# A change to a kernel

A Trainium2 kernel in raw Bass. Each change is traced through the code before it is run; then its result is given, and at the end why.

## The inputs

From the reference program:

~~~python
D_MODEL = 1024
BATCH = 1
SEQ = 256
DEPTH = 1
DEC_BATCH = 8
DEC_SEQ = 4
PAST_LEN = 2048
PAGE_SIZE = 128
POOL_WINDOWS = (2, 4, 8, 16)
POOL_GROUPS = len(POOL_WINDOWS)
POOL_GROUP_DIM = 128
POOL_DIM = POOL_GROUPS * POOL_GROUP_DIM
POOL_BUF = max(POOL_WINDOWS) - 1
N_HEADS = 8
HEAD_DK = 128
HEAD_DV = 128
QK_DIM = N_HEADS * HEAD_DK
V_DIM = N_HEADS * HEAD_DV
CONV_WIDTH = 4
CONV_DIM = 2 * QK_DIM + V_DIM
DELTA_CHUNK = 64
N_GROUPS = 4
EXPERTS_PER_GROUP = 8
N_EXPERTS = N_GROUPS * EXPERTS_PER_GROUP
TOP_K = 2
D_EXPERT = 256
IN_DIM = POOL_DIM + CONV_DIM + 2 * N_HEADS + V_DIM + 2 * D_MODEL
SPLITS = [int(s) for s in np.cumsum([POOL_DIM, CONV_DIM, N_HEADS, N_HEADS, V_DIM, D_MODEL])]
EPS = 1e-6
kernel_name = 'hybrid_pool_gdn_hmoe_step'
_drawn_inputs = setup_inputs
def setup_inputs(seed: int = 0) -> dict:
    key = jax.random.key(seed)
    ks = jax.random.split(key, 28)
    f32 = jnp.float32
    L = DEPTH
    def nrm(k, shape, scale):
        return jax.random.normal(k, shape, f32) * scale
    dt = jax.random.uniform(ks[11], (L, N_HEADS), f32, 0.001, 0.1)
    return {
        'x_prompt': nrm(ks[0], (BATCH, SEQ, D_MODEL), 1.0),
        'x_sample': nrm(ks[1], (DEC_BATCH, DEC_SEQ, D_MODEL), 1.0),
        'cache_pool': nrm(ks[2], (L, DEC_BATCH, POOL_BUF, POOL_DIM), 1.0),
        'cache_conv': nrm(ks[3], (L, DEC_BATCH, CONV_WIDTH - 1, CONV_DIM), 1.0),
        'state_delta': nrm(ks[4], (L, DEC_BATCH, N_HEADS, HEAD_DK, HEAD_DV), 0.3),
        'norm1_w': 1.0 + nrm(ks[5], (L, D_MODEL), 0.02),
        'w_in': nrm(ks[6], (L, D_MODEL, IN_DIM), D_MODEL ** -0.5),
        'w_pool': nrm(ks[7], (L, POOL_GROUPS, POOL_GROUP_DIM, POOL_GROUP_DIM), POOL_GROUP_DIM ** -0.5),
        'pool_scale': 1.0 + nrm(ks[8], (L, POOL_DIM), 0.1),
        'w_conv': nrm(ks[9], (L, CONV_WIDTH, CONV_DIM), CONV_WIDTH ** -0.5),
        'a_log': jnp.log(jax.random.uniform(ks[10], (L, N_HEADS), f32, 1.0, 16.0)),
        'dt_bias': jnp.log(jnp.expm1(dt)),
        'o_norm_w': 1.0 + nrm(ks[12], (L, HEAD_DV), 0.02),
        'w_branch_pool': nrm(ks[13], (L, POOL_DIM, D_MODEL), POOL_DIM ** -0.5),
        'w_branch_delta': nrm(ks[14], (L, V_DIM, D_MODEL), V_DIM ** -0.5),
        'w_out': nrm(ks[15], (L, D_MODEL, D_MODEL), D_MODEL ** -0.5),
        'norm2_w': 1.0 + nrm(ks[16], (L, D_MODEL), 0.02),
        'w_router_group': nrm(ks[17], (L, D_MODEL, N_GROUPS), D_MODEL ** -0.5),
        'b_router_group': nrm(ks[18], (L, N_GROUPS), 0.01),
        'w_router_expert': nrm(ks[19], (L, D_MODEL, N_GROUPS, EXPERTS_PER_GROUP), D_MODEL ** -0.5),
        'b_router_expert': nrm(ks[20], (L, N_GROUPS, EXPERTS_PER_GROUP), 0.01),
        'w_gate': nrm(ks[21], (L, N_EXPERTS, D_MODEL, D_EXPERT), D_MODEL ** -0.5),
        'w_up': nrm(ks[22], (L, N_EXPERTS, D_MODEL, D_EXPERT), D_MODEL ** -0.5),
        'w_down': nrm(ks[23], (L, N_EXPERTS, D_EXPERT, D_MODEL), D_EXPERT ** -0.5),
        'final_norm_w': 1.0 + nrm(ks[24], (D_MODEL,), 0.02),
    }
def setup_inputs(seed=0):
    import zlib
    import numpy as np
    out = dict(_drawn_inputs(seed))
    spreads = {}
    factors = {'b_router_expert': 5.374, 'final_norm_w': 2.856}
    for name, (base, spread) in spreads.items():
        noise = np.random.default_rng([zlib.crc32(name.encode()), seed]).standard_normal(out[name].shape)
        drawn = base * np.exp(spread * noise) if base else spread * noise
        out[name] = __import__('jax').numpy.asarray(drawn.astype(out[name].dtype))
    for name, factor in factors.items():
        out[name] = (out[name] * factor).astype(out[name].dtype)
    return out
~~~

## The kernel

This version passes the check below. Parts that the changes do not touch are left out, as marked.

~~~python
from contextlib import ExitStack
import concourse.bass as bass
from concourse import mybir
F32 = mybir.dt.float32
I32 = mybir.dt.int32
U32 = mybir.dt.uint32
ALU = mybir.AluOpType
ACT = mybir.ActivationFunctionType
AX = mybir.AxisListType
P = 128
D = 1024
KD = D // P
TP = 256
BD, TD = 8, 4
TS = BD * TD
T = TP + TS
TILES = [P, P, TS]
NT = len(TILES)
H = 8
DK = 128
NG = 4
PBUF = 15
CW = 4
NQKV = 3 * H
POOL_C, QKV_C = 0, NG * P
AB_C = QKV_C + NQKV * P
Z_C = AB_C + 2 * H
GATE_C = Z_C + H * P
NE, NGR, EPG = 32, 4, 8
FE = 256
QE = 4
CAP = P // QE
# ... lines 33 to 39 stand in the diff
EPS = 1e-6
SLOT = 8 * 256
RA = 6
PROJ = ([QKV_C + P * c for c in range(NQKV)] + [POOL_C + P * g for g in range(NG)]
        + [Z_C + P * h for h in range(H)] + [GATE_C + P * m for m in range(2 * KD)])
N_V, N_POOL, N_Z, N_GATE, N_PROJ = 2 * H, NQKV, NQKV + NG, NQKV + NG + H, len(PROJ)
IN_ITEMS = N_PROJ // 2
BP_ITEMS, BD_ITEMS, WO_ITEMS = 2, 4, 4
A_ITEMS = IN_ITEMS + BP_ITEMS + BD_ITEMS + WO_ITEMS
FAST = range(1, NQKV // 2)
SQUARES_AT = (2, 4, 7, 8)
HT, HK = T // 2, KD // 2
P1, P6, P5, P7, P2, P3, P4 = range(1, 8)
SUM2, SUM4, SUM7, SUM5, SUM6 = range(1, 6)
SLOT_OF = [i % 4 if i < NQKV // 2 else i % RA for i in range(A_ITEMS)]
def loads_in(s, upto=A_ITEMS):
    return sum(1 for i in range(upto) if SLOT_OF[i] == s)
def sums_slot(i):
    return 4 + i % 2
def reader_ahead(i, s):
    users = [j for j in range(i) if SLOT_OF[j] == s or (j in FAST and sums_slot(j) == s)]
    return max(users, default=None)
# ... lines 62 to 75 left out
TILE, HALF = 32, P // 2
# ... lines 77 to 98 left out
ORDER = (2, 0, 1)
LOGIT_BANK, RANK_BANK = {2: 6, 0: 7, 1: 6}, {2: 6, 0: 7, 1: 7}
PIECES = [(0, 0), (1, 0), (0, 1), (1, 1), (2, None)]
NY = len(PIECES)
LAST_PIECES = [(t, c) for half in range(2) for c in (2 * half, 2 * half + 1) for t in range(2)] + [(2, None)]
LAST_BACK = (0, 1, 4, 7)
PEEL = 2
FIRST_TURNS, TURN = 1 + NT + 2 * NT, 2 * NT + 1 + NT
def hybrid_step(nc, x_prompt, x_sample, cache_pool, cache_conv, state_delta, norm1_w, w_in, w_pool,
# ... lines 108 to 123 left out
    with ExitStack() as ctx:
# ... lines 125 to 129 left out
        arena = sb("arena", [P, ARENA])
# ... lines 131 to 140 left out
        X = low.take(2 * H * P)
# ... lines 142 to 150 left out
        St = X[:, 2 * 4 * P:2 * H * P].rearrange("p (h v) -> p h v", h=H)
# ... lines 152 to 169 left out
        at = T * 9 + 4 * 32
# ... lines 171 to 196 left out
        ident, ones, triU = [arena[:, kept_at + P * i:kept_at + P * i + P] for i in range(3)]
# ... lines 198 to 213 left out
        zb = X.rearrange("p (g r n) -> p g r n", g=SET, r=2)
# ... lines 215 to 219 left out
        Xc, Yt = by_tile(X[:, 0:2 * H * TILE], TILE), by_tile(X[:, 6 * H * TILE:8 * H * TILE], TILE)
        half = by_tile(X[:, 2 * H * TILE:6 * H * TILE], HALF)
# ... lines 222 to 225 left out
        sc = sb("sc", [P, 768])
        scat = [0]
        def scal(*dims):
            n = 1
            for d in dims:
                n *= d
            v = sc[:, scat[0]:scat[0] + n]
            scat[0] += n
            assert scat[0] <= 768
            if len(dims) == 2:
                v = v.rearrange("p (a b) -> p a b", a=dims[0])
            return v
        ss1, rs1 = scal(NT), scal(NT)
        ab = scal(NT, 2 * H)
        beta, g_ = scal(NT, H), scal(NT, H)
        t1, t2, t3, t4 = scal(NT, H), scal(NT, H), scal(NT, H), scal(NT, H)
        Gc, Gl = scal(NT, H), scal(NT, H)
        rqk = scal(NT, 2 * H)
        rq, rk = rqk[:, :, 0:H], rqk[:, :, H:2 * H]
        brk, nber, kds, eGl = scal(NT, H), scal(NT, H), scal(NT, H), scal(NT, H)
        nGc = scal(NT, H)
        eGd = scal(H, BD)
        NQ = 7
        qsrc, q4 = scal(NQ * H).rearrange("p (n h) -> p n h", n=NQ), scal(NQ * 2).rearrange("p (n j) -> p n j", n=NQ)
# ... lines 250 to 255 stand in the diff
        U4 = sb("U4", [TS, TS])
        B4 = sb("B4", [TS, TS])
        S4 = sb("S4", [TS, TS])
        qk_at = base_b + KD * T
        b = Cut(qk_at)
        x2 = b.take(2 * D).rearrange("p (n d) -> p n d", n=2)
        x2s = b.take(D // 4)
        slots.append(b.take(SLOT))
        n2_room = b.take(SLOT)
        n2b, n2bs = n2_room[:, 0:D], n2_room[:, D:D + D // 4]
        assert b.at <= qk_at + NQKV * T
        slots.extend(b.take(SLOT) for _ in range(3))
        G = b.take(NT * P).rearrange("p (n s) -> p n s", n=NT)
        back = b.take(T)
        assert b.at <= work0 and len(slots) == N_SLOTS
        x2p = b.take(2 * D).rearrange("p (n k q) -> p n k q", n=2, k=KD)
        x2d = b.take(D // 4).rearrange("p (k q) -> p k q", k=KD)
        h2T = b.take(KD * T).rearrange("p (k t) -> p k t", k=KD)
        xgT_room = b.take(KD * P)
        xgT = xgT_room.rearrange("p (k t) -> p k t", k=KD)
        actT = b.take(FE).rearrange("p (c t) -> p c t", c=2)
        assert b.at <= b_end, (b.at, b_end)
        slots.append(h2T.rearrange("p k t -> p (k t)")[:, 0:SLOT])
        slots.append(b.take(SLOT))
        slots.append(n2_room)
        slots.append(arena[:, base_b:base_b + SLOT])
        slots.append(b.take(SLOT))
        assert b.at <= kept_at, (b.at, kept_at)
        sg = arena[:, base_b + SLOT:base_b + SLOT + FE]
        assert base_b + SLOT + FE <= qk_at
        act_ = h2T.rearrange("p k t -> p (k t)")[:, SLOT:SLOT + FE]
        fnb, fnbs = slots[SPARES[1]][:, 0:D], slots[SPARES[1]][:, D:D + D // 4]
        fn_row = slots[SPARES[2]][0:1, 0:D]
        wr_room = sb("wr", [P, KD * RW])
        wr = wr_room[:, :].rearrange("p (k n) -> p k n", k=KD)
        rb_ = sb("rb_", [P, RW])
        late_room = sb("late_room", [P, NT * 264 + 3 * P])
        r = late_room[:, 0:NT * 264].rearrange("p (t n) -> p t n", t=NT)
        mi = sb("mi", [P, NT, 16], U32)
        e0 = sb("e0", [P, NE])
        over = sb("over", [P, ROUNDS])
        more_i = sb("more_i", [P, 1], I32)
        strU, column_no, same_tok = [late_room[:, NT * 264 + P * i:NT * 264 + P * i + P] for i in range(3)]
        Gw = [late_room[:, P * i:P * i + P] for i in (4, 5)] + [wr_room[:, 0:P]]
        second = [wr_room[:, P:2 * P], strU, triU]
        dn_home = (late_room[:, 0:D // 2], sc[:, 256:256 + D // 2])
        def dn(at, n):
            half = at * 2 // D
            return dn_home[half][:, at - D // 2 * half:at - D // 2 * half + n]
        kept = sb("kept", [P, 3 * 2 * NT])
        w12, cf, cc = [kept[:, 2 * NT * i:2 * NT * i + 2 * NT].rearrange("p (t k) -> p t k", t=NT) for i in range(3)]
        place = sb("place", [P, 1])
        homes = [Sd[:, 0], Sd[:, 1], rows_d, rbd_room, late_room[:, 0:BD * P]] + [stage[:, BD * P * i:BD * P * i + BD * P] for i in range(3)]
        state = [v if i < 2 else (v.rearrange("p r h i -> p (r h i)") if i == 2 else v).rearrange("p (b v) -> p b v", b=BD)
                 for i, v in enumerate(homes)]
        rcat = [0]
        def rcut(*dims):
            n = 1
            for d in dims:
                n *= d
            v = r[:, :, rcat[0]:rcat[0] + n]
            rcat[0] += n
            assert rcat[0] <= r.shape[2]
            return v.rearrange("p t (a b) -> p t a b", a=dims[0]) if len(dims) == 2 else v
        lg, mxg, mxe, pen = rcut(RW), rcut(8), rcut(8), rcut(NGR)
# ... lines 321 to 327 stand in the diff
        tail_mid = sb_small[:, 5:7]
        def last_place(t, c):
            return x2s if t == 2 else x2[:, t, 256 * c:256 * c + 256]
        class Sems(dict):
            def __missing__(self, n):
                self[n] = sem(n)
                return self[n]
        S = Sems()
        ring_in = [sem(f"ring_in{i}") for i in range(N_SLOTS + 1)] + [S["x_in1"], S["x_in2"], sem("ring_in_base"), S["sd_out"]]
        def item_read(i):
            if i < IN_ITEMS:
                return S["proj"], product(i, P4) if i in FAST else chunk(2 * i + 1)
            i -= IN_ITEMS
            if i < BP_ITEMS:
                return S["bp_pe"], 4 * (i + 1)
            i -= BP_ITEMS
            if i < BD_ITEMS:
                return S["bd_pe"], delta_product(i, P4)
            return S["wo_pe"], len(WO_STEPS)
        free = [0] * N_PROJ
        for n in range(N_PROJ):
            free[n] = (free[n - 1] if n else 0) + (1 if n // 2 in FAST else 2 if n < N_POOL else 3 if n < N_Z else 1)
# ... lines 350 to 353 left out
        def added(i, k):
            return NT + len((SUM2, SUM4, SUM7, SUM5, SUM6)) * FAST.index(i) + k
        def weights_summed(i, k):
            return 1 + 4 * FAST.index(i) + k
# ... lines 358 to 387 left out
        def _(sp):
# ... lines 389 to 393 left out
            def diagonal_blocks():
# ... lines 395 to 407 left out
                sp.dma_start(X[:, 0:2 * H * TILE], x_image).then_inc(S["diag"], 16)
# ... lines 409 to 443 left out
            for i in range(A_ITEMS):
# ... lines 445 to 474 left out
                if i == RA + 15:
                    sp.wait_ge(S["memsets"], 1)
                    sp.dma_start(x_image, X[:, 0:2 * H * TILE]).then_inc(S["diag"], 16)
# ... lines 478 to 487 left out
                if i in STORE_AT:
                    store_states(STORE_AT.index(i))
# ... lines 490 to 521 left out
            part_load(1, w_up, QE + 1, SPARES[1])
            sp.wait_ge(S["bd_dve"], KD + 1)
            part_load(1, w_down, QE, EARLY_DOWN)
            for e, s in enumerate(ODD_GATES):
                sp.wait_ge(S["wo_pe"], WO_STEPS.index((1, WO_SLOTS.index(s))) + 1)
                part_load(1, w_gate, QE + e, s)
            part_load(1, w_up, QE + 3, SPARES[3])
            sp.wait_ge(S["xp_pool"], len(WO_STEPS))
            part_load(1, w_up, QE + 2, SPARES[2])
            sp.wait_ge(S["lgt"], NT)
            part_load(1, w_up, QE, SPARES[0])
            def pair_loads(i, ahead):
                first, then = (i % (QUADS // 2)) * (2 * QE), (ahead % (QUADS // 2)) * (2 * QE)
                gates(2 * i + 2, then, 0)
                if isinstance(i, int) and i == 0:
                    downs(1, first + QE)
                    ups(2, then)
                    gates(3, then + QE, 1)
                else:
                    ups(2 * i + 1, first + QE)
                    downs(2 * i + 1, first + QE)
                    gates(2 * i + 3, then + QE, 1)
# ... lines 544 to 550 left out
            last = ((end - 1) % (QUADS // 2)) * (2 * QE) + QE
# ... lines 552 to 567 left out
        def _(pool):
            chain = [0]
            def link(ins):
                chain[0] += 1
                ins.then_inc(S["pool_chain"], 1)
                pool.wait_ge(S["pool_chain"], chain[0])
            def fill(view, parts, pattern, base, mult, op, keep=1.0, other=0.0):
                link(nc.gpsimd.memset(view, keep))
                link(nc.gpsimd.affine_select(out=view, in_=view, compare_op=op, fill=other, base=base,
                                             pattern=pattern, channel_multiplier=mult))
            link(nc.gpsimd.memset(ident, 1.0))
            link(nc.gpsimd.memset(ones, 1.0))
            nc.gpsimd.affine_select(out=ident, in_=ident, compare_op=ALU.is_equal, fill=0.0, base=0,
                                    pattern=[[1, P]], channel_multiplier=-1).then_inc(S["masks"], 1)
            fill(triU, P, [[1, P]], 0, -1, ALU.is_ge)
            fill(above, P, [[1, P]], 0, -1, ALU.is_ge, 0.0, NEVER)
            for u in (U4, B4, S4):
                link(nc.gpsimd.memset(u[:, :], 1.0))
                v = u[:, :].rearrange("p (b t) -> p b t", t=TD)
                link(nc.gpsimd.affine_select(out=v, in_=v, compare_op=ALU.is_ge, fill=0.0, base=0,
                                             pattern=[[-TD, BD], [0, TD]], channel_multiplier=1))
                link(nc.gpsimd.affine_select(out=v, in_=v, compare_op=ALU.is_ge, fill=0.0, base=TD - 1,
                                             pattern=[[TD, BD], [0, TD]], channel_multiplier=-1))
            for u, b0 in ((U4, 0), (S4, -1)):
                link(nc.gpsimd.affine_select(out=u[:, :], in_=u[:, :], compare_op=ALU.is_ge, fill=0.0, base=b0,
                                             pattern=[[1, TS]], channel_multiplier=-1))
            link(nc.gpsimd.memset(lower, 1.0))
            link(nc.gpsimd.memset(lower[:, TILE // 2:TILE], 0.0))
            for q in range(7, 0, -1):
                v = lower[:, 0:TILE // 2]
                link(nc.gpsimd.affine_select(out=v, in_=v, compare_op=ALU.is_ge, fill=float(q % 2 == 0), base=-16 * q,
                                             pattern=[[0, TILE // 2]], channel_multiplier=1))
            link(nc.gpsimd.memset(bmask, 1.0))
            link(nc.gpsimd.affine_select(out=bmask, in_=bmask, compare_op=ALU.is_ge, fill=0.0, base=0,
                                         pattern=[[-TD, BD]], channel_multiplier=1))
            link(nc.gpsimd.affine_select(out=bmask, in_=bmask, compare_op=ALU.is_ge, fill=0.0, base=TD - 1,
                                         pattern=[[TD, BD]], channel_multiplier=-1))
            link(nc.gpsimd.memset(one_of_32, 0.0))
            link(nc.gpsimd.affine_select(out=one_of_32, in_=one_of_32, compare_op=ALU.not_equal, fill=1.0, base=0,
                                         pattern=[[1, 4], [-1, 32]], channel_multiplier=0))
            link(nc.gpsimd.memset(eye4, 0.0))
            for q in range(P // TS):
                link(nc.gpsimd.affine_select(out=eye4, in_=eye4, compare_op=ALU.not_equal, fill=1.0, base=-TS * q,
                                             pattern=[[-1, TS]], channel_multiplier=1))
            link(nc.gpsimd.iota(invc, pattern=[[1, 16]], base=1, channel_multiplier=0,
                                allow_small_or_imprecise_dtypes=True))
            link(nc.gpsimd.iota(e0[:, :], pattern=[[1, NE]], base=0, channel_multiplier=0,
                                allow_small_or_imprecise_dtypes=True))
            link(nc.gpsimd.iota(over[:, :], pattern=[[CAP, ROUNDS]], base=0, channel_multiplier=0,
                                allow_small_or_imprecise_dtypes=True))
            nc.gpsimd.iota(place[:, :], pattern=[[1, 1]], base=0, channel_multiplier=1,
                           allow_small_or_imprecise_dtypes=True).then_inc(S["masks"], 1)
# ... lines 620 to 676 left out
            nc.gpsimd.memset(X, 0.0).then_inc(S["memsets"], 1)
# ... lines 678 to 681 left out
            nc.gpsimd.affine_select(out=xd, in_=xd, compare_op=ALU.not_equal, fill=1.0, base=0,
                                    pattern=[[1, 16], [-1, 16]], channel_multiplier=0).then_inc(S["memsets"], 1)
# ... lines 684 to 709 left out
            nc.gpsimd.memset(X[:, 2 * H * TILE:6 * H * TILE], 0.0).then_inc(S["memsets"], 1)
            pool.wait_ge(S["sub_done"], 1)
            for h in range(H):
                nc.gpsimd.tensor_tensor(state[h], state[h], eGd[:, h, :].unsqueeze(2).to_broadcast([P, BD, P]),
                                        ALU.mult).then_inc(S["sd_mul"], 1)
            def sum_delta_weights(j):
                item = IN_ITEMS + BP_ITEMS + j
                w = slots[SLOT_OF[item]].rearrange("p (k n) -> p k n", k=KD)
                a11, a12, a21, a22 = w[:, 0:HK, 0:P], w[:, HK:KD, 0:P], w[:, 0:HK, P:2 * P], w[:, HK:KD, P:2 * P]
                s1, s2, s3, s4 = [delta_sums(j)[:, i] for i in range(4)]
                pool.wait_ge(ring_in[SLOT_OF[item]], 16 * loads_in(SLOT_OF[item], item + 1))
                if j >= 2:
                    pool.wait_ge(S["bd_pe"], delta_product(j - 2, P4))
                nc.gpsimd.tensor_tensor(s1, a21, a22, ALU.add).then_inc(S["cols"], 1)
                pool.wait_ge(S["cols"], delta_summed(j, 1))
                nc.gpsimd.tensor_tensor(s2, s1, a11, ALU.subtract).then_inc(S["cols"], 1)
                nc.gpsimd.tensor_tensor(s3, a11, a21, ALU.subtract).then_inc(S["cols"], 1)
                pool.wait_ge(S["cols"], delta_summed(j, 2))
                nc.gpsimd.tensor_tensor(s4, a12, s2, ALU.subtract).then_inc(S["cols"], 1)
            pool.wait_ge(S["y_pe"], 3)
            pool.wait_ge(S["merge"], N_MERGE)
            sum_delta_weights(0)
# ... lines 732 to 737 stand in the diff
                link(nc.gpsimd.affine_select(out=same_tok[:, :], in_=same_tok[:, :], compare_op=ALU.not_equal, fill=1.0,
                                             base=shift, pattern=[[-1, P]], channel_multiplier=1))
            pool.wait_ge(S["misc_in"], 16 * 5)
            link(nc.gpsimd.memset(wr[:, :, NGR:8], 0.0))
            nc.gpsimd.memset(rb_[:, NGR:8], LOW).then_inc(S["cols"], 1)
            for j in range(1, BD_ITEMS):
                sum_delta_weights(j)
            pool.wait_ge(S["y_done"], N_Y)
            pool.wait_ge(S["nb_in"], 16 * 5)
            for n, (t, j) in enumerate(WO_STEPS):
                pool.wait_ge(S["wo_dve"], n + 1)
                if t == 2:
                    nc.gpsimd.tensor_tensor(x2d, x2s.rearrange("p (q k) -> p k q", k=KD), n2bs.rearrange("p (q k) -> p k q", k=KD),
                                            ALU.mult).then_inc(S["xp_pool"], 1)
                else:
                    cols = slice(256 * j, 256 * j + 256)
                    nc.gpsimd.tensor_tensor(x2p[:, t, :, TS * j:TS * j + TS], x2[:, t, cols].rearrange("p (q k) -> p k q", k=KD),
                                            n2b[:, cols].rearrange("p (q k) -> p k q", k=KD), ALU.mult).then_inc(S["xp_pool"], 1)
            pool.wait_ge(S["xp"], NT + 3)
            for t in range(2):
                pool.wait_ge(S["wo_sq"], len(WO_STEPS) + t + 1)
# ... lines 759 to 761 left out
        def _(act):
            chain = [0]
            def link(ins):
                chain[0] += 1
                ins.then_inc(S["act_chain"], 1)
                act.wait_ge(S["act_chain"], chain[0])
# ... lines 768 to 777 left out
            def x_root(t):
                act.wait_ge(S["sums"], ORDER.index(t) + 1)
# ... lines 780 to 992 left out
            def step_square(n):
# ... lines 994 to 996 left out
                nc.scalar.activation(xgT_room[:, 256 * (n % 4):256 * (n % 4) + 256], src, ACT.Square,
# ... lines 998 to 1007 left out
            def root(t):
                act.wait_ge(S["z_dve"], 2 * ORDER.index(t) + 1)
                nc.scalar.activation(rs1[:, t:t + 1], rs1[:, t:t + 1], ACT.Sqrt).then_inc(S["z_root"], 1)
            def scale_rows(t):
                act.wait_ge(S["z_dve"], 2 * ORDER.index(t) + 2)
# ... lines 1013 to 1108 left out
            before = end * (2 * NY) - NY
            def square(to, src, room, added):
                act.wait_ge(S["m_yadd"], before + added)
# ... lines 1112 to 1119 left out
            for t in range(2):
                square(lead[:, t:t + 1], x2[:, t, 0:512], xgT_room[:, 512 * t:512 * t + 512], 3 + t)
            act.wait_ge(S["m_dn1"], end * 2 + 1)
            nc.scalar.activation(dn(768, 256), ps[3][:, 0:256], ACT.Copy).then_inc(S["m_dnA"], 1)
            for j in range(4, 8):
                t, c = LAST_PIECES[j]
                act.wait_ge(S["wo_sq"], len(WO_STEPS) + 2)
                square((tail_mid if c == 2 else tail_sq)[:, t:t + 1], last_place(t, c),
                       xgT_room[:, 256 * (j - 4):256 * (j - 4) + 256], j + 1)
# ... lines 1129 to 1140 left out
        def _(pe):
# ... lines 1142 to 1145 left out
            def warm(n):
                for _ in range(n):
                    last = mm(ps[5][:, T:T + P], ones, ident, start=True, stop=True)
# ... lines 1149 to 1154 left out
            def scale_rows_out(t):
                m = TILES[t]
                pe.wait_ge(S["xn"], ORDER.index(t) + 2)
                mm(ps[t][:, T:T + m], ones[0:m, :], rs_diag[0:m, t, 0:m], start=True, stop=True).then_inc(S["x_t"], 1)
# ... lines 1159 to 1183 left out
            def block_product(to, left, right, first=True):
                for k in range(HK):
                    last = mm(to[:, 0:HT], left[:, k, :], right[:, k, :], start=(first and k == 0), stop=(k == HK - 1),
                              skip_group_check=True)
# ... lines 1188 to 1259 left out
            def decay_sums():
                bank = ps[7][:, T:T + 192]
                pe.wait_ge(S["g_done"], 1)
                for t in range(2):
                    mm(bank[:, 64 + 8 * t:72 + 8 * t], triU, g_[:, t], start=False, stop=True, skip_group_check=True)
                    mm(bank[:, 96 + 8 * t:104 + 8 * t], ones, g_[:, t], start=False, stop=True, skip_group_check=True)
                mm(bank[0:TS, 80:88], U4[:, :], g_[0:TS, 2], start=False, stop=True, skip_group_check=True)
                mm(bank[0:TS, 112:120], B4[:, :], g_[0:TS, 2], start=False, stop=True, skip_group_check=True)
                mm(bank[:, 128:192], ones[0:TS, :], gbd[0:TS].rearrange("p h b -> p (h b)"),
                   start=False, stop=True, skip_group_check=True).then_inc(S["pe_G"], 1)
            def nothing():
                pass
            for i in FAST:
# ... lines 1273 to 1280 left out
                if i in SQUARES_AT:
                    squares(SQUARES_AT.index(i))
# ... lines 1283 to 1326 left out
            def sample_rows():
                pe.wait_ge(S["decrb"], 3)
                pe.wait_ge(S["wp_ev"], NG)
                for g, own in enumerate(QUAD):
                    mm(ps[7][own, 0:6 * TS], ones[0:TS, 0:TS], rbd[:, g].rearrange("p r j i -> p (r j i)"), start=True, stop=True)
# ... lines 1332 to 1543 left out
            early, late = range(NG // 2), range(NG // 2, NG)
# ... lines 1545 to 1549 left out
            branch_pool(0, late)
# ... lines 1551 to 1555 left out
            branch_pool(1, late)
# ... lines 1557 to 1571 left out
            branch_pool(4, late)
# ... lines 1573 to 1578 left out
            def delta_block(bank, left, right, first=True):
                for k in range(HK):
                    last = mm(bank[:, 0:HT], left[:, k, :], right[:, k, :], start=(first and k == 0), stop=(k == HK - 1),
                              skip_group_check=True)
# ... lines 1583 to 1613 left out
            def wo_half(n, ks):
                t, j = WO_STEPS[n]
                bank = ps[4 + n % 2]
                for k in ks:
                    if n == 0:
                        pe.wait_ge(S["bd_dve"], k + 1)
                    if t == 2:
                        for q in range(WO_ITEMS):
                            w = slots[SLOT_OF[A_ITEMS - WO_ITEMS + q]].rearrange("p (k n) -> p k n", k=KD)
                            last = mm(bank[TS * q:TS * q + TS, 0:256], merged[:, k, TP:T], w[:, k, :],
                                      start=(k == 0), stop=(k == KD - 1))
                    else:
                        w = slots[SLOT_OF[A_ITEMS - WO_ITEMS + j]].rearrange("p (k n) -> p k n", k=KD)
                        last = mm(bank[:, 0:256], merged[:, k, P * t:P * t + P], w[:, k, :],
# ... lines 1628 to 1635 left out
                    src = x2s[:, P * c:P * c + P] if t == 2 else x2[:, t, 256 * j + P * c:256 * j + P * c + P]
                    last = flip(ps[2 + n % 2][:, P * c:P * c + P], src, P)
                last.then_inc(S["h2_t"], 1)
            def step_logits(n):
                t, j = WO_STEPS[n]
                if n <= LAST_STEP - 1:
                    pe.wait_ge(S["h2_ev"], n + 1)
                else:
                    pe.wait_ge(S["h2_last"], 1)
                if n == 0:
                    pe.wait_ge(S["bd_dve"], KD + 1)
                chunks = range(KD) if t == 2 else (2 * j, 2 * j + 1)
                for k in chunks:
                    for own in ([slice(TS * g, TS * g + TS) for g in range(4)] if t == 2 else [slice(0, P)]):
                        last = mm(ps[LOGIT_BANK[t]][own, 0:RW], h2T[:, k, P * t:P * t + TILES[t]], wr[:, k, :],
                                  start=(k == 0), stop=(k == KD - 1))
                if chunks[-1] == KD - 1:
                    last.then_inc(S["lgt"], 1)
            def step_rank(t, earlier, own):
                bank = ps[RANK_BANK[t]]
                before = ORDER[:ORDER.index(t)]
# ... lines 1657 to 1669 stand in the diff
                    to = ps[k // 4][:, P * (k % 4):P * (k % 4) + P]
                    if t == 2:
                        for g in range(4):
                            own = slice(TS * g, TS * g + TS)
                            ins = mm(to[own, :], x2d[own, k, :], G[own, 2, :],
                                     start=(first and k % 4 == 0), stop=(last_tile and k % 4 == 3), skip_group_check=True)
                    else:
                        ins = mm(to, x2p[:, t, k, :], G[:, t, :],
                                 start=(first and k % 4 == 0), stop=(last_tile and k % 4 == 3), skip_group_check=True)
                    if last_tile and k % 4 == 3:
                        ins.then_inc(S[f"m_g{k // 4}"], 1)
            def sample_squares(n):
                if n == 1:
                    pe.wait_ge(S["wo_sq"], 1)
                else:
                    pe.wait_ge(S["wo_sq"], len(WO_STEPS) + len(LAST_PIECES) - 2)
                mm(ps[7][:, 0:1], same_tok[:, :], oss[:, 2, 0:1] if n == 1 else tail_sq[:, 2:3],
                   start=True, stop=True).then_inc(S["ssq_pe"], 1)
            for n in range(len(WO_STEPS)):
                if n == 0:
                    for j in range(WO_ITEMS):
# ... lines 1691 to 1702 left out
                if n == 6:
                    pe.wait_ge(S["seating"], 2)
# ... lines 1705 to 1711 left out
            pe.wait_ge(S["seating"], 4)
# ... lines 1713 to 1724 left out
            def rank_totals():
                for s in ORDER:
                    m = TILES[s]
                    last = mm(ps[6][:, 0:NE], ones[0:m, :], picks[0:m, s, :], start=(s == ORDER[0]), stop=(s == ORDER[-1]))
# ... lines 1729 to 1732 left out
            def loaded(table, i, u):
                n = i + 1 if table in (EVEN_GATES, ODD_GATES) else 2 * i + u + 1
                for s in table:
                    base = loads_in(s) if s < RA else 0
# ... lines 1737 to 1742 left out
                    if (s in UPS or s == DOWNS[0]) and not (isinstance(n, int) and n == 1):
                        base -= 1
                    pe.wait_ge(ring_in[s], (n + base) * 16)
            def products(i, u, table, to):
                w = [slots[s].rearrange("p (k n) -> p k n", k=KD) for s in table]
                for k in range(KD):
                    if table in (EVEN_GATES, ODD_GATES) and k == 4:
                        pe.wait_ge(S["m_xg1"], 2 * i + u + 1)
                    for e in range(QE):
                        last = mm(to[CAP * e:CAP * e + CAP, 0:FE], xgT[:, k, CAP * e:CAP * e + CAP], w[e][:, k, :],
# ... lines 1753 to 1776 left out
            def final_weights():
                pe.wait_ge(S["nb_in"], 16 * 6)
                pe.wait_ge(S["m_sg"], 2 * PEEL)
                for c in range(2):
                    for at in (0, 256):
                        last = mm(ps[c][:, at:at + 256], ones[0:1, :], fn_row[:, 512 * c + at:512 * c + at + 256],
                                  start=True, stop=True)
                    last.then_inc(S["lgt"], 1)
                for g in range(4):
                    last = mm(ps[2][TS * g:TS * g + TS, FE:2 * FE], ones[0:1, 0:TS], fn_row[:, 256 * g:256 * g + 256],
# ... lines 1787 to 1794 left out
            def down_half(u, table, half):
                for c in range(2):
                    for e in range(QE):
                        w = slots[table[e]].rearrange("p (c n) -> p c n", c=2)
                        last = mm(ps[5 + half][CAP * e:CAP * e + CAP, :], actT[:, c, CAP * e:CAP * e + CAP],
                                  w[:, c, 512 * half:512 * half + 512], start=(c == 0), stop=(c == 1))
                last.then_inc(S[f"m_dn{half}"], 1)
            def way_back(q, u, pieces):
                for j in pieces:
                    t, half = PIECES[j]
                    bank = ps[4 if (NY * u + j) % 2 else 7]
# ... lines 1806 to 1811 left out
                    if t == 2:
                        for g in range(4):
                            last = mm(bank[TS * g:TS * g + TS, 0:256], back[:, TP:T], dn(256 * g, 256),
                                      start=True, stop=True)
                    else:
                        last = mm(bank[:, :], back[:, P * t:P * t + P], dn(512 * half, 512),
                                  start=True, stop=True)
                    last.then_inc(S["m_y"], 1)
            def last_down(half, part, c):
                bank = ps[((5, 2), (6, 3))[half][part]]
                at = 512 * half + 256 * part
                for e in range(QE):
                    w = slots[LAST_DOWNS[e]].rearrange("p (c n) -> p c n", c=2)
                    last = mm(bank[CAP * e:CAP * e + CAP, 0:256], actT[:, c, CAP * e:CAP * e + CAP],
                              w[:, c, at:at + 256], start=(c == 0), stop=(c == 1))
                return last
            def last_back(q, pieces):
                for j in pieces:
                    t, c = LAST_PIECES[j]
                    bank = ps[LAST_BACK[j % 4]]
                    if j >= 4:
                        pe.wait_ge(S["m_yadd"], (q + 1) * NY + (j - 3))
                    if t == 2:
                        for g in range(4):
                            last = mm(bank[TS * g:TS * g + TS, 0:256], back[:, TP:T], dn(256 * g, 256),
                                      start=True, stop=True)
                    else:
                        last = mm(bank[:, 0:256], back[:, P * t:P * t + P], dn(256 * c, 256),
# ... lines 1840 to 1870 left out
            def last_pair(i):
# ... lines 1872 to 1891 left out
                pe.wait_ge(S["last_in0"], 16 * QE)
# ... lines 1893 to 1897 left out
                pe.wait_ge(S["last_in1"], 16 * QE)
# ... lines 1899 to 1905 left out
                pe.wait_ge(S["ab_in"], 16 * (3 + QE))
# ... lines 1907 to 1924 left out
        def _(dve):
            V = nc.vector
            chain = [0]
            def link(ins):
                chain[0] += 1
                ins.then_inc(S["dve_chain"], 1)
                dve.wait_ge(S["dve_chain"], chain[0])
            def last_as(ins, s, v):
                ins.then_inc(S[s], 1)
                dve.wait_ge(S[s], v)
            def spread(v, m, n):
                return v.unsqueeze(2).to_broadcast([m, v.shape[1], n])
            last_as(V.memset(sc[:, :], 1.0), "xn", 1)
            def x_mean(t):
                m = TILES[t]
                dve.wait_ge(S["sq_sum"], ORDER.index(t) + 1)
                V.tensor_scalar(rs1[0:m, t:t + 1], ss1[0:m, t:t + 1], 1.0 / D, EPS, ALU.mult, ALU.add).then_inc(S["sums"], 1)
            def x_scale(t):
                m = TILES[t]
                dve.wait_ge(S["root_tap"], ORDER.index(t) + 1)
                link(V.reciprocal(rs1[0:m, t:t + 1], rs1[0:m, t:t + 1]))
                V.tensor_scalar(rs_diag[0:m, t, 0:m], ident[0:m, 0:m], rs1[0:m, t:t + 1], None, ALU.mult).then_inc(S["xn"], 1)
            def x_scale_rows(t):
                dve.wait_ge(S["x_t"], ORDER.index(t) + 1)
# ... lines 1949 to 1959 left out
            last_as(V.tensor_copy(smallT[:, 0:117], ps[7][:, T:T + 117]), "small_ev", 1)
# ... lines 1961 to 1980 left out
            def conv(n, first, last=CW - 1):
# ... lines 1982 to 1984 left out
                for j in range(first, last + 1):
                    ins = V.scalar_tensor_tensor(c, e[:, j:j + NACC], smallT[:, NQKV * j + n:NQKV * j + n + 1], c,
# ... lines 1987 to 1991 left out
            def later_tokens(n, src, bank):
                e = E[n % 3]
                dve.wait_ge(S["raw_cp"], n - 2)
                V.tensor_tensor(e[:, CW - 1 + HT:CE], src[:, 0:TP - HT], bank[:, 0:TP - HT], ALU.add)
                return V.tensor_tensor(e[:, CE:EW].rearrange("p (b r) -> p b r", b=BD)[:, :, CW - 1:],
                                       src[:, TP - HT:HT].rearrange("p (b t) -> p b t", b=BD),
                                       bank[:, TP - HT:HT].rearrange("p (b t) -> p b t", b=BD), ALU.add)
# ... lines 1999 to 2056 left out
            def decays_in():
                bank = ps[7][:, T:T + 192]
                dve.wait_ge(S["pe_G"], 1)
                dve.wait_ge(S["g_done"], 1)
                for t, m in enumerate(TILES):
                    link(V.tensor_copy(Gc[0:m, t, :], bank[0:m, 64 + 8 * t:72 + 8 * t]))
                    link(V.tensor_copy(Gl[0:m, t, :], bank[0:m, 96 + 8 * t:104 + 8 * t]))
            def decays_end():
                bank = ps[7][:, T:T + 192]
                link(V.tensor_copy(eGd, bank[:, 128:192].rearrange("p (h b) -> p h b", h=H)))
# ... lines 2067 to 2070 left out
            def squares_by_token():
                dve.wait_ge(S["ssd"], 5)
                for t, m in enumerate(TILES):
# ... lines 2074 to 2076 left out
                    link(V.tensor_scalar(q, by_head[:, 0:2, :], float(DK), EPS * DK, ALU.mult, ALU.add))
# ... lines 2078 to 2136 left out
            def window(g):
# ... lines 2138 to 2152 left out
                last_as(V.scalar_tensor_tensor(pooled[:, g, TP:T].rearrange("p (b t) -> p b t", b=BD), new(src), 1.0 / w,
# ... lines 2154 to 2163 left out
            def prep(h):
# ... lines 2165 to 2173 left out
                for c in range(2):
                    for j, (to, by) in enumerate(((aqT, Dt[:, P * c:P * c + P]), (AT, AT[:, 2 * h + c, :]))):
                        ins = V.scalar_tensor_tensor(to[:, 2 * h + c, :], products[:, TP * c + P * j:TP * c + P * j + P],
# ... lines 2177 to 2211 left out
            def sample_values():
# ... lines 2213 to 2217 left out
                last_as(V.tensor_copy(vnq, quads(ps[7][:, 0:2 * P])), "decdve", 8)
# ... lines 2219 to 2253 left out
            for i in range(1, 16):
# ... lines 2255 to 2257 left out
                ins = V.tensor_reduce(xd[:, i, 0:i], pr, AX.X, ALU.add)
# ... lines 2259 to 2262 left out
            def tiles_flipped():
                dve.wait_ge(S["diag"], 16 * 19)
                V.transpose(XTc.rearrange("p g c -> p (g c)"), X[:, 0:2 * H * TILE]).then_inc(S["xt_ev"], 1)
# ... lines 2266 to 2300 left out
            def scan_r(n):
# ... lines 2302 to 2305 left out
                ins = V.tensor_tensor(by_head(R4), by_head(ps[2][:, :]), spread(beta[:, c, own], P, P), ALU.mult)
                if c == 1:
                    link(ins)
                    dve.wait_ge(S["ks_pe"], hg + 1)
                    for i in range(SET):
                        at = slice(P * i, P * i + P)
                        ins = V.scalar_tensor_tensor(R4[:, at], ps[0][:, at], nber[:, c, SET * hg + i:SET * hg + i + 1], R4[:, at],
# ... lines 2313 to 2320 left out
            def scan_s(n):
# ... lines 2322 to 2325 left out
                else:
                    for i in range(SET):
                        h = SET * hg + i
                        ins = V.scalar_tensor_tensor(St[:, h, :], St[:, h, :], eGl[:, 1, h:h + 1], ps[6][:, P * i:P * i + P],
# ... lines 2330 to 2357 left out
                V.scalar_tensor_tensor(v, src, smallT[:, 108:109], v, ALU.mult, ALU.mult).then_inc(S["y_done"], 1)
# ... lines 2359 to 2401 left out
            V.tensor_tensor(zsum[:, 0], b12, b11, ALU.subtract).then_inc(S["y_done"], 1)
            V.tensor_tensor(zsum[:, 2], b22, b12, ALU.subtract).then_inc(S["y_done"], 1)
            branch_pool(6)
            dve.wait_ge(S["y_done"], N_Y + 1)
            V.tensor_tensor(zsum[:, 1], b22, zsum[:, 0], ALU.subtract).then_inc(S["y_done"], 1)
            branch_pool(7)
            dve.wait_ge(S["y_done"], N_Y + 3)
            V.tensor_tensor(zsum[:, 3], b21, zsum[:, 1], ALU.subtract).then_inc(S["y_done"], 1)
# ... lines 2410 to 2446 left out
            def row_scale(t):
# ... lines 2448 to 2454 left out
                dve.wait_ge(S["z_root"], ORDER.index(t) + 1)
                V.reciprocal(rs1[:, t:t + 1], rs1[:, t:t + 1]).then_inc(S["z_dve"], 1)
                dve.wait_ge(S["z_dve"], 2 * ORDER.index(t) + 2)
            def lead_sum(t):
                dve.wait_ge(S["wo_sq"], 4 * t + 4)
                link(V.tensor_reduce(lead[:, t:t + 1], oss[:, t, 0:WO_ITEMS - 1], AX.X, ALU.add))
                link(V.tensor_scalar(lead[:, t:t + 1], lead[:, t:t + 1], D * EPS, None, ALU.add))
            def pick(t):
                dve.wait_ge(S["lgt"], ORDER.index(t) + 1)
                link(V.scalar_tensor_tensor(lg[:, t, :], ps[LOGIT_BANK[t]][:, 0:RW], rs1[:, t:t + 1], rb_[:, :],
                                            ALU.mult, ALU.add))
                link(V.max(mxg[:, t, :], lg[:, t, 0:8]))
                link(V.max_index(mi[:, t, 0:8], mxg[:, t, :], lg[:, t, 0:8]))
                link(V.tensor_scalar(pen[:, t, :], e0[:, 0:NGR], mi[:, t, 0:1], LOW, ALU.not_equal, ALU.mult))
                le = lg[:, t, 8:RW].rearrange("p (g e) -> p g e", g=NGR)
                link(V.tensor_tensor(le, le, spread(pen[:, t, :], P, EPG), ALU.add))
                link(V.max(mxe[:, t, :], lg[:, t, 8:RW]))
                link(V.max_index(mi[:, t, 8:16], mxe[:, t, :], lg[:, t, 8:RW]))
                link(V.tensor_tensor(oh[:, t], e0[:, :].unsqueeze(1).to_broadcast([P, 2, NE]), spread(mi[:, t, 8:10], P, NE),
                                     ALU.is_equal))
                V.tensor_tensor(picks[:, t, :], oh[:, t, 0, :], oh[:, t, 1, :], ALU.add).then_inc(S["seating"], 1)
            def seat(t):
# ... lines 2477 to 2490 stand in the diff
                    row_scale(2)
                if n == 2:
                    pick(2)
                if n == 4:
                    seat(2).then_inc(S["m_G"], 1)
                    lead_sum(0)
                if n == 5:
                    row_scale(0)
                    pick(0)
                if n == 6:
                    seat(0).then_inc(S["m_G"], 1)
                if n == 7:
                    lead_sum(1)
            dve.wait_ge(S["h2_t"], len(WO_STEPS))
            V.tensor_copy(h2T[:, KD - 2:KD, P:2 * P], ps[2 + LAST_STEP % 2][:, 0:256].rearrange("p (c t) -> p c t", c=2)).then_inc(S["h2_last"], 1)
            row_scale(1)
            pick(1)
            seat(1).then_inc(S["m_G"], 1)
            V.tensor_tensor(eg4, lg[:, :, 0:NGR], mxg[:, :, 0:1].to_broadcast([P, NT, NGR]), ALU.subtract).then_inc(S["rt_d"], 1)
            V.tensor_tensor(ed, mxe[:, :, 1:2], mxe[:, :, 0:1], ALU.subtract).then_inc(S["rt_d"], 1)
            def wait_from(s, v):
                if not isinstance(v, int) or v >= 1:
                    dve.wait_ge(s, v)
            def rows_in(q):
                dve.wait_ge(S["m_g0"], q + 1)
# ... lines 2516 to 2521 stand in the diff
            link(V.scalar_tensor_tensor(cf, rnd, float(NE * CAP - CAP), spot, ALU.mult, ALU.add))
            dve.wait_ge(S["rt_e"], 2)
            link(V.tensor_reduce(pg, eg4, AX.X, ALU.add))
            link(V.tensor_scalar(w12[:, :, 1:2], ed, 1.0, None, ALU.add))
            link(V.tensor_tensor(w12[:, :, 0:1], w12[:, :, 1:2], pg, ALU.mult))
            link(V.reciprocal(w12[:, :, 0:1], w12[:, :, 0:1]))
            V.tensor_tensor(w12[:, :, 1:2], w12[:, :, 0:1], ed, ALU.mult).then_inc(S["rt_d"], 1)
            dve.wait_ge(S["ranked"], NT + 1)
            link(V.tensor_reduce(cnt, ps[6][:, 0:NE], AX.X, ALU.max))
            link(V.tensor_tensor(itc, cnt.to_broadcast([P, ROUNDS]), over[:, :], ALU.is_gt))
            link(V.tensor_reduce(itf, itc, AX.X, ALU.add))
            V.tensor_scalar(more_i[:, :], itf, float(QUADS // 2), -float(QUADS // 2), ALU.mult, ALU.add).then_inc(S["route"], 1)
            def seats_of_next(src, turns):
                V.tensor_scalar(cc, src, float(P), None, ALU.subtract).then_inc(S["turns"], 1)
                dve.wait_ge(S["turns"], turns + 1)
                for t in ORDER:
                    V.tensor_scalar(G[:, t, :], column_no[:, :], cc[:, t, 0:1], None, ALU.is_equal).then_inc(S["turns"], 1)
                dve.wait_ge(S["turns"], turns + (1 + NT))
                for t in ORDER:
                    ins = V.scalar_tensor_tensor(G[:, t, :], column_no[:, :], cc[:, t, 1:2], G[:, t, :], ALU.is_equal, ALU.add)
                ins.then_inc(S["m_G"], 1)
            def seat_weights(src, turns):
                for t in ORDER:
                    m = TILES[t]
                    for k, to in ((0, Gw[t][0:m, :]), (1, second[t][0:m, :])):
                        V.tensor_scalar(to, column_no[0:m, :], src[0:m, t, k:k + 1], w12[0:m, t, k:k + 1], ALU.is_equal,
                                        ALU.mult).then_inc(S["turns"], 1)
                dve.wait_ge(S["turns"], turns + 2 * NT)
                for t in ORDER:
                    m = TILES[t]
                    ins = V.tensor_tensor(Gw[t][0:m, :], Gw[t][0:m, :], second[t][0:m, :], ALU.add)
# ... lines 2553 to 2563 left out
            def add_pieces(q, u, pieces):
                for j in pieces:
                    t, half = PIECES[j]
                    bank = ps[4 if (NY * u + j) % 2 else 7]
                    dve.wait_ge(S["m_y"], q * NY + (j + 1))
                    v = x2s if t == 2 else x2[:, t, 512 * half:512 * half + 512]
                    V.tensor_tensor(v, v, bank[:, 0:v.shape[1]], ALU.add).then_inc(S["m_yadd"], 1)
# ... lines 2571 to 2664 left out
~~~

## The check

Each version is built for the chip and then run in the instruction-level simulator with its race detector on. The run must end, and the outputs must be finite and agree with the reference within bounds. A version can fail by a data race, a semaphore race, a deadlock, NaN or inf, wrong values, a read of memory that it has not written, or a refusal by the build. The simulator fills memory that was never written with NaN and refuses most reads of bytes that still belong to an earlier tile.

## Change 1, to the kernel above

~~~diff
--- before.py
+++ after.py
@@ -33,7 +33,7 @@
 ROUNDS = -(-T // CAP)
 QUADS = NE // QE
 MORE_MAX = (ROUNDS - 1) * QUADS // 2
-FAR = 1.0e6
+STEP = 1024
 NEVER = -1.0e30
 LOW = -3.0e38
 RW = 8 + NE
@@ -250,6 +250,7 @@
         Gc4, rk4, rq4, beta4, nber4, kds4, qs4 = [q4[:, i, :] for i in range(NQ)]
         oss, orr = scal(NT, H), scal(NT, H)
         gbd = scal(H, BD)
+        seat_code, expert_code = sc[:, 604:604 + P], sc[:, 604 + P:604 + P + NE]
         sb_small = sb("sb_small", [P, 64])
         dtb, alog = sb_small[:, 8:8 + H], sb_small[:, 16:16 + H]
         bmask, invc = sb_small[:, 24:24 + BD], sb_small[:, 32:48]
@@ -321,7 +322,7 @@
         oh, prode = rcut(2, NE), rcut(2, NE)
         picks = rcut(NE)
         eg4, ed, pg = rcut(NGR), rcut(1), rcut(1)
-        rank, spot, late, near, rnd = rcut(2), rcut(2), rcut(2), rcut(2), rcut(2)
+        code, rank, spot, rnd = rcut(2), rcut(2), rcut(2), rcut(2)
         full = rcut(2, ROUNDS - 1)
         cnt, itf, itc = sb_small[:, 1:2], sb_small[:, 2:3], sb_small[:, 48:48 + ROUNDS]
         lead, tail_sq = sb_small[:, 3:5], sb_small[:, 57:61]
@@ -732,6 +733,10 @@
             pool.wait_ge(S["sd_out"], 16 * H)
             fill(strU[:, :], P, [[1, P]], -1, -1, ALU.is_ge)
             link(nc.gpsimd.iota(column_no[:, :], pattern=[[1, P]], base=0, channel_multiplier=0,
+                                allow_small_or_imprecise_dtypes=True))
+            link(nc.gpsimd.iota(seat_code.rearrange("p (e c) -> p e c", e=QE), pattern=[[STEP, QE], [1, CAP]], base=0,
+                                channel_multiplier=0, allow_small_or_imprecise_dtypes=True))
+            link(nc.gpsimd.iota(expert_code, pattern=[[STEP // P, NE]], base=0, channel_multiplier=0,
                                 allow_small_or_imprecise_dtypes=True))
             link(nc.gpsimd.memset(same_tok[:, :], 0.0))
             for shift in range(-P + TS, P, TS):
@@ -1657,13 +1662,15 @@
                 if own:
                     pe.wait_ge(S["seating"], 2 * ORDER.index(t) + 1)
                 if earlier:
+                    mm(bank[:, 0:NE], ones, expert_code, start=True, stop=False, skip_group_check=True)
                     for s in before:
                         m = TILES[s]
-                        mm(bank[:, 0:NE], ones[0:m, :], picks[0:m, s, :], start=(s == before[0]), stop=False)
+                        mm(bank[:, 0:NE], ones[0:m, :], picks[0:m, s, :], start=False, stop=False, skip_group_check=True)
                 if own:
                     m = TILES[t]
                     for at in range(0, P, m):
-                        last = mm(bank[at:at + m, 0:NE], strU[0:m, 0:m], picks[0:m, t, :], start=(not before), stop=True)
+                        last = mm(bank[at:at + m, 0:NE], strU[0:m, 0:m], picks[0:m, t, :], start=False, stop=True,
+                                  skip_group_check=True)
                     last.then_inc(S["ranked"], 1)
             def gathers(t, first=False, last_tile=False):
                 for k in range(KD):
@@ -2477,14 +2484,9 @@
                 dve.wait_ge(S["ranked"], ORDER.index(t) + 1)
                 link(V.tensor_tensor(prode[:, t], oh[:, t], ps[RANK_BANK[t]][:, 0:NE].unsqueeze(1).to_broadcast([P, 2, NE]),
                                      ALU.mult))
-                last_as(V.tensor_reduce(rank[:, t, :], prode[:, t], AX.X, ALU.add), "seating", 2 * ORDER.index(t) + 2)
-                link(V.scalar_tensor_tensor(spot[:, t, :], mi[:, t, 8:10], float(CAP), rank[:, t, :], ALU.mult, ALU.add))
-                link(V.tensor_scalar(late[:, t, :], rank[:, t, :], float(CAP), FAR, ALU.is_ge, ALU.mult))
-                link(V.tensor_tensor(near[:, t, :], spot[:, t, :], late[:, t, :], ALU.add))
-                return seat_rows(t, near)
-            def seat_rows(t, seats):
-                link(V.tensor_scalar(G[:, t, :], column_no[:, :], seats[:, t, 0:1], None, ALU.is_equal))
-                return V.scalar_tensor_tensor(G[:, t, :], column_no[:, :], seats[:, t, 1:2], G[:, t, :], ALU.is_equal, ALU.add)
+                last_as(V.tensor_reduce(code[:, t, :], prode[:, t], AX.X, ALU.add), "seating", 2 * ORDER.index(t) + 2)
+                link(V.tensor_scalar(G[:, t, :], seat_code, code[:, t, 0:1], None, ALU.is_equal))
+                return V.scalar_tensor_tensor(G[:, t, :], seat_code, code[:, t, 1:2], G[:, t, :], ALU.is_equal, ALU.add)
             for n in range(len(WO_STEPS)):
                 step_evac(n)
                 if n == 1:
@@ -2516,6 +2518,8 @@
                 wait_from(S["m_up"], q)
                 V.tensor_copy(xgT[:, 0:4, :].rearrange("p k t -> p (k t)"), ps[0][:, :]).then_inc(S["m_xg0"], 1)
             rows_in(0)
+            link(V.scalar_tensor_tensor(rank, mi[:, :, 8:10], -float(STEP), code, ALU.mult, ALU.add))
+            link(V.scalar_tensor_tensor(spot, mi[:, :, 8:10], float(CAP), rank, ALU.mult, ALU.add))
             link(V.tensor_tensor(full, rank.unsqueeze(3).to_broadcast([P, NT, 2, ROUNDS - 1]),
                                  over[:, 1:].unsqueeze(1).unsqueeze(1).to_broadcast([P, NT, 2, ROUNDS - 1]), ALU.is_ge))
             link(V.tensor_reduce(rnd, full, AX.X, ALU.add))
~~~

### Trace

**1. Hunks in order.**
- Constants: `FAR` goes, `STEP = 1024` comes.
- `seat_code` = `sc[:, 604:732]`, `expert_code` = `sc[:, 732:764]`.
- rcut: `late` and `near` go, `code` comes.
- Pool: two linked iotas after `column_no`.
- PE `step_rank`: a matmul of `ones` with `expert_code`, `start=True`; all others `start=False`. Banks 6 and 7, columns 0:32.
- DVE `seat`: the reduce writes `code`; G comes from comparing `seat_code` with `code`.
- DVE after `rows_in(0)`: `rank` and `spot` for all tiles.

**2. Bytes of `sc`.** Running sum of the `scal` calls: ss1, rs1 6; ab 54; beta, g_ 102; t1 to t4 198; Gc, Gl 246; rqk 294; brk, nber, kds, eGl 390; nGc 414; eGd 478; qsrc 534; q4 548; oss, orr 596; gbd 660. The new views cover 604 to 763 of 768, so they are in bounds. They overlap `gbd` (596:660) and the second `dn_home`, `sc[:, 256:768]`. `oss` (548:572), still read by `sample_squares(1)`, is clear of them.

**3. Is `gbd` still live when Pool overwrites it?** Its printed reader is `decay_sums`, on PE, in the delta preparation. Pool reaches the iotas after `pool.wait_ge(S["y_pe"], 3)` and `pool.wait_ge(S["sd_out"], 16 * H)`. `y_pe` is raised by later PE work, and the Trainium skill's TensorE page says that matmuls start and complete in program order. The writer of `gbd` precedes `g_done`, for which `decay_sums` waits. The initial `V.memset(sc)` is far behind as well. The overlay is ordered.

**4. Does `dn` overwrite the codes too early?** `dn` holds down-projection results. Those need xgT, which needs gathers over G, hence all three `seat(t).then_inc(S["m_G"], 1)`. The last read of `seat_code` is in `seat(1)`; the last read of `expert_code` is in a PE matmul before `ranked`. Later rounds use `column_no` in `seats_of_next`. No later printed line reads the new names.

**5. Do PE and DVE see the Pool writes?** Both iotas are linked, so `pool_chain` is awaited before Pool continues. Afterwards come the `rb_` memset with `cols` and `sum_delta_weights(1..3)`, also on `cols`. PE's delta products consume those sums before the output projection, and the ranks come later still. The exact PE waits on `cols` are left out, but PE also needs `strU`, `wr` and the sums, written around the same place. DVE's reads of `seat_code` follow its `ranked` wait, which follows PE. `seat_code` is written before `expert_code` on the linked chain, so the same path covers both.

**6. Values of the new tables.** `expert_code[e] = 8*e`, since STEP // P = 8. Summed over 128 partitions by `ones`, each output row receives 1024*e: 0 for e=0, 31744 for e=31. The iota fills all 128 partitions, which equals K. Adding a rank of at most 287 stays exact in fp32 and below the next multiple of 1024. `seat_code` column 32e+c is 1024e+c, at most 3103. Equality with code = 1024*expert+rank holds only for expert < 4 and rank < 32. The old code compared column 32*expert+rank and added FAR for rank ≥ 32, so G is the same. Unpicked experts have `oh` = 0, so the large offset is removed before the reduce.

**7. Accumulation, t=2.** `before` is empty. With `earlier` and `own`, PE waits for `seating` 1, so `pick(2)` has finished reading logits from bank 6. Then the `ones` matmul with start covers 128 partitions and columns 0:32, and four matmuls at partitions 0, 32, 64, 96 add `strU` products. By the PSUM page, `first_mm` clears the bits of its bank and quadrants and then sets the written ones; non-start matmuls add there. Correct.

**8. t=0 and t=1.** t=0, bank 7: `seating` 3 protects the logits, then 1024e, the counts of tile 2, and its own prefix. t=1, bank 7: PE waits `seating` 4, so `seat(0)` has read bank 7. Whether it runs as one call or as an earlier part and an own part, the single start precedes the rest, and the own part adds.

**9. Could t=2 be called with `earlier` false?** Formerly this would have been harmless, because the loop was empty and `start=(not before)` was true. Now it would add ranks onto the logits in bank 6 and give wrong seats. The calls are in left-out lines, which the diff does not alter. The printed lines do not decide it; nothing printed shows a false value.

**10. DVE chain in `seat`.** `last_as` makes DVE wait for `code` before using it as a pointer scalar, needed because a same-engine read after write is unsafe by the VectorE page. The first G write is linked before the second. The `seating` value 2*index+2 is unchanged. `code[:, t, 0:1]` is fp32 [P, 1], a legal scalar.

**11. Deferred `rank` and `spot`.** After `rows_in(0)`, rank = -1024*expert + code, exact. `mi` columns 8:10 were written by linked `max_index` instructions, and no printed line rewrites them. Both operations use [P, 3, 2] views and are linked. `spot` = 32*expert+rank, as before; `full` and `cf` read them only afterwards. Tile 2 is filled on all 128 partitions, because `pick` and the four rank matmuls cover them.

**12. Removed names.** Printed readers of `near`, `late` and `FAR` were all within the old `seat`; `seat_rows` was called there only. The PE-side `early, late` is a separate local. The rcut total falls by two columns per tile. In the left-out part any use cannot be checked.

**13. Weighing.** Ordering, capacity, exactness and bank starts hold in the printed lines. The riskiest access is the overlay of `gbd`, closed by Pool's `y_pe` wait; the residual doubt is the unseen tile-2 call. The forecast is that the version passes.

Verdict before the run: it passes the check (chance of passing: 83 in 100).

### Result

The version passed the check. It also gave the right result on a Trainium2 chip.

## Why change 1 passed

A near version failed with a data race:

~~~text
RaceCondition: Single-core race (core 0)
WRITE(arena) without proper synchronization with prior op WRITE(arena) which is Pool instruction #187, but this WRITE is only synchronized with Pool instructions through #179.
Prior Instruction I-938 :  PL Iota wait:S[pool_chain]>=61 out=[dt.float32@arena_set+44704:[[50560, 128], [1, 128]]] pattern=[[1024, 4], [1, 32]] base=0 channel_multiplier=0  update:S[pool_chain]++1
Current Instruction I-6377 : DVE TensorTensor out=[dt.float32@arena_set+44160:[[50560, 128], [1, 576]]] in=[dt.float32@arena_set+35088:[[50560, 128], [288, 4], [1, 144]], dt.float32@arena_set+33936:[[50560, 128], [288, 4], [1, 144]]] op=AluOpType.subtract  update:S[y_done]++1
~~~

From that version to this one:

~~~diff
--- before.py
+++ after.py
@@ -251,4 +251,5 @@
         oss, orr = scal(NT, H), scal(NT, H)
         gbd = scal(H, BD)
+        seat_code, expert_code = sc[:, 604:604 + P], sc[:, 604 + P:604 + P + NE]
         sb_small = sb("sb_small", [P, 64])
         dtb, alog = sb_small[:, 8:8 + H], sb_small[:, 16:16 + H]
@@ -274,5 +275,4 @@
         xgT_room = b.take(KD * P)
         xgT = xgT_room.rearrange("p (k t) -> p k t", k=KD)
-        seat_code, expert_code = xgT_room[:, 0:P], xgT_room[:, P:P + NE]
         actT = b.take(FE).rearrange("p (c t) -> p c t", c=2)
         assert b.at <= b_end, (b.at, b_end)
~~~

The easiest place to break was where the two new tables live, because Pool writes them while DVE is still on the delta branch. The near version put them at `xgT_room[:, 0:P]` and `xgT_room[:, P:P + NE]`. Its message names Pool's iota with pattern `[[1024, 4], [1, 32]]`, the `seat_code` iota, at offset 44704. It also names a DVE subtract of 576 columns from 44160 that increments `y_done`, likely one of the `zsum` lines. Counted in elements, that write ends at 44736 and covers the table's first 32 columns. DVE had synchronized with Pool only through #179, and the iota is #187. DVE had passed no wait on the iota or on a later Pool instruction, and Pool none on that subtract, so nothing ordered the pair.

This version uses `sc[:, 604:604 + P]` and the 32 columns after it. The cuts of `sc` end at 660, so only `gbd` (596:660) overlaps from before. Its printed reader is `decay_sums`, and Pool first passes `pool.wait_ge(S["y_pe"], 3)`. The later tenant is `dn` in `sc[:, 256:768]`; it needs gathered rows, hence every `m_G` from `seat`, which is after the last table reads. The rule, from the message, is that two writes to the same bytes by two different engines need a semaphore path between them.

The arithmetic also holds: 8e summed over 128 partitions is 1024e, and ranks stay at or below 287.

The trace in hindsight. The forecast was right. Steps 2 to 4 decided it: they placed the tables at 604:764, found the overlap with `gbd` and `dn_home`, and ordered both neighbours. The offsets, the code values and the freed columns (10 become 8 per tile) recount correctly. Step 3 rests on left-out lines for the writer of `gbd` and the increments of `y_pe`; step 5 for PE's waits on `cols`; steps 8 and 9 for how `step_rank` is called. The pass settles, for the simulator, the doubt of step 9 about tile 2 adding onto logits, and that of step 12 about leftover names. The correct chip result is separate evidence for that run. The trace did not consider other rooms for the tables, such as the one that raced.

To carry over. When a new table is laid over a shared room, list every earlier and later user of those exact columns on every engine, and find the semaphore path between each of them and the new write.
